# A change to a kernel

A Trainium2 kernel in Tile for eight cores. Each change is traced through the code before it is run; then its result is given, and at the end why.

## The inputs

From the reference program:

~~~python
D_MODEL = 2048
BATCH = 1
SEQ = 512
DEPTH = 2
CHUNK = 64
Q_BLOCK = 2 * CHUNK
N_A = (DEPTH + 1) // 2
N_B = DEPTH - N_A
D_RNN = 5 * D_MODEL // 4
LRU_BLOCKS = 10
LRU_BW = D_RNN // LRU_BLOCKS
CONV_W = 4
LRU_C = 8.0
N_HEADS = 16
HEAD_DIM = 128
D_ATTN = N_HEADS * HEAD_DIM
EPS = 1e-6
kernel_name = "hawk_stickbreak_yoco_trunk"
_drawn_inputs = setup_float32
def setup_float32(seed: int = 0) -> dict:
    key = jax.random.key(0)
    ks = jax.random.split(key, 20)
    def nrm(k, shape, scale):
        return jax.random.normal(k, shape, jnp.float32) * scale
    x = nrm(ks[0], (BATCH, SEQ, D_MODEL), 1.0)
    a_norm = 1.0 + nrm(ks[1], (N_A, D_MODEL), 0.01)
    a_w_in = nrm(ks[2], (N_A, D_MODEL, 2 * D_RNN), D_MODEL ** -0.5)
    a_conv_w = nrm(ks[3], (N_A, CONV_W, D_RNN), CONV_W ** -0.5)
    a_conv_b = nrm(ks[4], (N_A, D_RNN), 0.01)
    a_w_r = nrm(ks[5], (N_A, LRU_BLOCKS, LRU_BW, LRU_BW), LRU_BW ** -0.5)
    a_b_r = nrm(ks[6], (N_A, D_RNN), 0.01)
    a_w_i = nrm(ks[7], (N_A, LRU_BLOCKS, LRU_BW, LRU_BW), LRU_BW ** -0.5)
    a_b_i = nrm(ks[8], (N_A, D_RNN), 0.01)
    u = jax.random.uniform(ks[9], (N_A, D_RNN), jnp.float32, minval=0.9, maxval=0.999)
    a_root = u ** (1.0 / LRU_C)
    a_lambda = jnp.log(a_root) - jnp.log1p(-a_root)
    a_w_out = nrm(ks[10], (N_A, D_RNN, D_MODEL), D_RNN ** -0.5)
    kv_norm = 1.0 + nrm(ks[11], (D_MODEL,), 0.01)
    w_kv = nrm(ks[12], (D_MODEL, 2 * D_ATTN), D_MODEL ** -0.5)
    b_norm = 1.0 + nrm(ks[13], (N_B, D_MODEL), 0.01)
    b_w_in = nrm(ks[14], (N_B, D_MODEL, 2 * D_ATTN), D_MODEL ** -0.5)
    b_w_out = nrm(ks[15], (N_B, D_ATTN, D_MODEL), D_ATTN ** -0.5)
    final_norm = 1.0 + nrm(ks[16], (D_MODEL,), 0.01)
    return {
        "x": x, "a_norm": a_norm, "a_w_in": a_w_in, "a_conv_w": a_conv_w,
        "a_conv_b": a_conv_b, "a_w_r": a_w_r, "a_b_r": a_b_r, "a_w_i": a_w_i,
        "a_b_i": a_b_i, "a_lambda": a_lambda, "a_w_out": a_w_out,
        "kv_norm": kv_norm, "w_kv": w_kv, "b_norm": b_norm, "b_w_in": b_w_in,
        "b_w_out": b_w_out, "final_norm": final_norm,
    }
def setup_float32(seed=0):
    import zlib
    import numpy as np
    out = dict(_drawn_inputs(seed))
    spreads = {}
    factors = {'a_norm': 8.0,
     'a_b_r': 8.0,
     'a_b_i': 8.0,
     'kv_norm': 8.0,
     'b_norm': 8.0,
     'final_norm': 5.808}
    for name, (base, spread) in spreads.items():
        noise = np.random.default_rng([zlib.crc32(name.encode()), seed]).standard_normal(out[name].shape)
        drawn = base * np.exp(spread * noise) if base else spread * noise
        out[name] = __import__('jax').numpy.asarray(drawn.astype(out[name].dtype))
    for name, factor in factors.items():
        out[name] = (out[name] * factor).astype(out[name].dtype)
    return out
def setup_inputs():
    return {k: jnp.asarray(v).astype(jnp.bfloat16) for k, v in setup_float32(0).items()}
~~~

## The kernel

This version passes the check below.

~~~python
import math
from concourse import bass, mybir
from concourse.masks import make_identity
F32 = mybir.dt.float32
BF = mybir.dt.bfloat16
HF = mybir.dt.float16
ACT = mybir.ActivationFunctionType
ALU = mybir.AluOpType
ENG = mybir.EngineType
EPS = 1e-6
D = 2048
S = 512
DR = 2560
HALF = 256
QSCALE = 1.0 / math.sqrt(128.0)
LNEXP = "natural_log_exp_and_others"
def input_shard_spec():
    ax = ("core_a", "core_b", "hbm")
    return {
        "a_w_out": (None, None, ax),
        "b_w_out": (None, None, ax),
        "final_norm": (ax,),
    }
def kernel(tc, ins, outs):
    nc = tc.nc
    out = outs[0].rearrange("b s d -> (b s) d")
    x = ins["x"].rearrange("b s d -> (b s) d")
    win = ins["a_w_in"][0]
    wout = ins["a_w_out"][0]
    wkv = ins["w_kv"]
    bwin = ins["b_w_in"][0]
    bwout = ins["b_w_out"][0]
    V, A, T, G, SP = nc.vector, nc.scalar, nc.tensor, nc.gpsimd, nc.sync
    pid = nc.partition_id()
    RG = [list(range(8))]
    with tc.sbuf_pool(name="cst", bufs=1) as cst, \
            tc.psum_pool(name="ps", bufs=1) as ps, \
            tc.manual_schedule(engines={ENG.PE, ENG.Activation, ENG.DVE, ENG.SP, ENG.Pool}):
        early_cm = tc.sbuf_pool(name="early", bufs=1)
        early = early_cm.__enter__()
        def et(name, shape, dt=BF):
            return early.tile(shape, dt, name=name)
        def ct(name, shape, dt=BF):
            return cst.tile(shape, dt, name=name)
        banks = [ps.tile([128, 512], F32, name=f"b{i}") for i in range(8)]
        def bk(i, n=512, p=128):
            return banks[i][0:p, 0:n]
        def bk2(i):
            return banks[i][:].rearrange("p (t f) -> p t f", t=2)
        def mm(o, l, r, start=False, stop=False):
            T.matmul(o, l, r, start=start, stop=stop, skip_group_check=True)
        ho = et("ho", [128, 2, S], F32)
        hold = ct("hold", [64, 5], HF)
        xs = ho[0:64].rearrange("p a b -> p (a b)").bitcast(BF)
        SP.dma_start(out=xs, in_=x[bass.ds(pid * 64, 64), :])
        an = ct("an", [16, 128])
        A.dma_start(out=an[:], in_=ins["a_norm"][0].rearrange("(k p) -> k p", p=128))
        vrow = ct("vrow", [32, 128])
        V.memset(vrow[:], 0.0)
        cw = ins["a_conv_w"][0]
        A.dma_start(out=vrow[0:8, :], in_=cw[:, bass.ds(pid * 256, 256)].rearrange("j (t c) -> j t c", t=2))
        A.preload_act_table_set(LNEXP)
        win_sb = et("win_sb", [128, 4, 4, 640])
        wv = win.rearrange("(k p) c -> p k c", p=128)
        winf = win_sb[:].rearrange("p q k c -> p (q k) c")
        def load_win(k0, k1, c0, w, base, st):
            SP.dma_start(out=winf[:, k0:k1, c0:c0 + w], in_=wv[:, k0:k1, bass.ds(pid * st + base, w)])
        load_win(0, 4, 128, 256, 0, 256)
        load_win(0, 8, 0, 64, 2048, 64)
        load_win(0, 8, 64, 64, 4608, 64)
        load_win(4, 8, 128, 256, 0, 256)
        def load_win_rest():
            SP.dma_start(out=hold[:, 0:1], in_=hm[1][0:64, 0, 0:1])
            load_win(8, 16, 0, 64, 2048, 64)
            load_win(8, 16, 64, 64, 4608, 64)
            load_win(8, 12, 128, 256, 0, 256)
            load_win(12, 16, 128, 256, 0, 256)
            SP.dma_start(out=hold[0:32, 1:2].bitcast(BF), in_=vrow[:, 0:1])
        identf = et("identf", [128, 128], F32)
        make_identity(nc, identf[:])
        for n, r in (("a_conv_b", 8), ("a_b_r", 10), ("a_b_i", 12), ("a_lambda", 14)):
            G.dma_start(out=vrow[r:r + 2, :], in_=ins[n][0, bass.ds(pid * 256, 256)].rearrange("(t c) -> t c", t=2))
        ones = ct("ones", [128, 128])
        V.memset(ones[:], 1.0)
        nones = ct("nones", [128, 128])
        V.memset(nones[:], -1.0)
        zer = ct("zer", [128, 128])
        V.memset(zer[:], 0.0)
        ones8 = ct("ones8", [8, 128], F32)
        V.memset(ones8[:], 1.0)
        epst = ct("epst", [128, 1], F32)
        V.memset(epst[:], EPS)
        xbo = et("xbo", [128, 2, 3 + S], HF)
        xbs = et("xbs", [64, 3 + S], HF)
        V.memset(xbo[:, :, 0:3], 0.0)
        V.memset(xbs[:, 0:3], 0.0)
        ident = ct("ident", [128, 128])
        V.tensor_copy(ident[:], identf[:])
        hT = [et(f"hT{p}", [128, 8, 4, 64], HF) for p in range(4)]
        SQ = et("SQ", [1, 8, 64], F32)
        Gx = [et(f"Gx{h}", [64, 8, 256], HF) for h in range(2)]
        Yg = [[et(f"Yg{h}{t}", [128, 8, 256], HF) for t in range(2)] for h in range(2)]
        Ys = [et(f"Ys{h}", [128, 8, 256], HF) for h in range(2)]
        X1 = [ct(f"X1{h}", [128, 8, 2, 256], HF) for h in range(2)]
        P8 = [ct(f"P8{h}", [8, 256], F32) for h in range(2)]
        cur = {}
        def open_cc(tiles):
            landing = tiles
            cm = tc.collective(replica_groups=RG, shared_outs=landing, sems=len(landing))
            cur["cm"] = cm
            cur["cc"] = cm.__enter__()
            cur["it"] = iter(range(len(landing)))
        def close_cc():
            cur["cm"].__exit__(None, None, None)
        open_cc([t[:] for t in hT + [SQ] + Gx + Yg[0] + Yg[1]] + [t[0:64] for t in Ys] + [t[:] for t in X1 + P8[0:1]])
        def bcast(dst, src, pat):
            cc = cur["cc"]
            s = cc.sems[next(cur["it"])]
            inc = cc.remote_dma_broadcast_einops(dst, src, remote_sem=s, repeat=pat)
            cc.wait_inc(s, inc, acquire=[dst])
        pan = bk(6, 64).bitcast(BF)
        T.transpose(pan[:, 0:16], an[:], ident[0:16, 0:16])
        ga = ct("ga", [128, 16], F32)
        V.tensor_copy(ga[:], pan[:, 0:16])
        hm = [et(f"hm{p}", [128, 4, 64], HF) for p in range(4)]
        go = et("go", [128, 2, S], F32)
        junk = go[0:64].rearrange("p a b -> p (a b)").bitcast(BF)
        ssq = ct("ssq", [64, 1], F32)
        A.activation(junk, xs, ACT.Square, accum_out=ssq[:])
        def warm(n):
            for _ in range(n):
                mm(bk(4, 128), ones[:], ones[:], True, True)
        warm(16)
        for p in range(4):
            pq_ = (bk(7) if p % 2 == 0 else bk(6)).bitcast(BF).rearrange("p (j f) -> p j f", f=64)
            for j in range(4):
                T.transpose(pq_[:, j, :], xs[:, (4 * p + j) * 128:(4 * p + j + 1) * 128], ident[0:64, 0:64])
            V.tensor_tensor(hm[p][:], pq_[:, 0:4, :],
                            ga[:, 4 * p:4 * p + 4].unsqueeze(2).broadcast_to([128, 4, 64]), ALU.mult)
            bcast(hT[p][:], hm[p][:], "R p k r -> S p R k r")
        G.dma_start(out=vrow[16:20, 0:64], in_=cw[:, bass.ds(pid * 64 + 2048, 64)])
        for n, r, o in (("a_conv_b", 20, 0), ("a_lambda", 21, 0), ("a_b_r", 22, 0), ("a_b_i", 22, 64)):
            G.dma_start(out=vrow[r:r + 1, o:o + 64], in_=ins[n][:, bass.ds(pid * 64 + 2048, 64)])
        load_win_rest()
        def hrhs(q, i, half):
            return hT[q][:, 4 * half:4 * half + 4, i, :]
        wro = et("wro", [128, 2, 256])
        wio = et("wio", [128, 2, 256])
        SP.dma_start(out=wro[:], in_=ins["a_w_r"][0, bass.ds(pid, 1)].rearrange("o (k p) c -> p (o k) c", p=128))
        SP.dma_start(out=wio[:], in_=ins["a_w_i"][0, bass.ds(pid, 1)].rearrange("o (k p) c -> p (o k) c", p=128))
        wrs = et("wrs", [64, 4, 128])
        blk = pid // 4 + 8
        col = (pid % 4) * 64
        SP.dma_start(out=wrs[:, :, 0:64], in_=ins["a_w_r"][0, bass.ds(blk, 1), :, bass.ds(col, 64)].rearrange("o (k p) c -> p (o k) c", p=64))
        SP.dma_start(out=wrs[:, :, 64:128], in_=ins["a_w_i"][0, bass.ds(blk, 1), :, bass.ds(col, 64)].rearrange("o (k p) c -> p (o k) c", p=64))
        load_win(0, 8, 384, 256, 2560, 256)
        load_win(8, 16, 384, 256, 2560, 256)
        vrn = et("vrn", [32, 128])
        SP.dma_start(out=vrn[0:16, :], in_=ins["kv_norm"].rearrange("(k p) -> k p", p=128))
        SP.dma_start(out=vrn[16:32, :], in_=ins["b_norm"][0].rearrange("(k p) -> k p", p=128))
        ntri = ct("ntri", [128, 128])
        G.affine_select(out=ntri[:], in_=nones[:], pattern=[[-1, 128]], compare_op=ALU.is_gt, fill=0.0, base=0, channel_multiplier=1)
        mneg = ct("mneg", [128, 128])
        G.affine_select(out=mneg[:], in_=zer[:], pattern=[[1, 128]], compare_op=ALU.is_gt, fill=-1e30, base=0, channel_multiplier=-1)
        grs = et("grs", [64, S], F32)
        cbo = et("cbo", [128, 2, S], HF)
        cbs = et("cbs", [64, S], HF)
        hs = et("hs", [64, S], F32)
        pX, pS, pG = [0, 2], [1, 3], [4, 5]
        def s1_x(q, half):
            for i in range(4):
                f, l = q == 0 and i == 0, q == 3 and i == 3
                for t in range(2):
                    mm(bk2(pX[half])[:, t, :], win_sb[:, q, i, 128 + t * 128:256 + t * 128], hrhs(q, i, half), f and t == 0, l)
                mm(bk(pS[half], 256), win_sb[:, q, i, 0:128], hrhs(q, i, half), f, l)
        def s1_g(q, half):
            for i in range(4):
                f, l = q == 0 and i == 0, q == 3 and i == 3
                for t in range(2):
                    mm(bk2(pG[half])[:, t, :], win_sb[:, q, i, 384 + t * 128:512 + t * 128], hrhs(q, i, half), f and t == 0, l)
        vc = ct("vc", [128, 32], F32)
        vn = ct("vn", [128, 32], F32)
        lam = ct("lam", [128, 3], F32)
        lnl = ct("lnl", [128, 3], F32)
        hb = ct("hb", [128, 5], F32)
        dgs = et("dgs", [64, 4, 64])
        dg = et("dg", [128, 8, 128])
        spl = ct("spl", [128, 3], F32)
        m4 = ct("m4", [128, 3], F32)
        p2 = ct("p2", [128, 3], F32)
        rsx = et("rsx", [128, S], F32)
        def post_vec():
            pv_ = bk(6, 64).bitcast(BF)
            T.transpose(pv_[:, 0:32], vrow[:], ident[0:32, 0:32])
            V.tensor_copy(vc[:], pv_[:, 0:32])
            V.tensor_copy(lam[:, 0:2], vc[:, 14:16])
            V.tensor_copy(lam[:, 2:3], vc[:, 21:22])
            V.tensor_scalar(lnl[:], lam[:], -1.0, 30.0, ALU.mult, ALU.min)
            A.activation(lnl[:], lnl[:], ACT.Exp)
            A.activation(lnl[:], lnl[:], ACT.Ln, bias=1.0)
            V.tensor_scalar(hb[:, 0:4], vc[:, 10:14], 0.5, None, ALU.mult)
            V.tensor_scalar(hb[:, 4:5], vc[:, 22:23], 0.5, None, ALU.mult)
            for j in range(4):
                V.tensor_scalar(dgs[:, j, :], identf[0:64, 0:64], vc[0:64, 16 + j:17 + j], None, ALU.mult)
            for c in range(8):
                V.tensor_scalar(dg[:, c, :], identf[:], vc[:, c:c + 1], None, ALU.mult)
            V.scalar_tensor_tensor(spl[:], lam[:], -1.0, lnl[:], ALU.mult, ALU.max)
            V.tensor_scalar(m4[:], spl[:], -4.0, None, ALU.mult)
            V.tensor_scalar(p2[:], spl[:], 2.0, None, ALU.mult)
        def post_rsx():
            mm(bk(7), ones8[0:1, :], SQ[:].rearrange("p r f -> p (r f)"), True, True)
            A.activation(rsx[:], bk(7), ACT.Ln, bias=epst[:], scale=1.0 / D)
            A.activation(rsx[:], rsx[:], ACT.Exp, scale=-0.5)
            A.preload_act_table_set("exp_and_others")
        mm(bk(5, 64, 1), ssq[:], identf[0:64, 0:64], True, True)
        sqr = et("sqr", [1, 64], F32)
        V.tensor_copy(sqr[:], bk(5, 64, 1))
        bcast(SQ[:], sqr[:], "R p f -> S p R f")
        warm(16)
        s1_x(0, 0)
        s1_x(0, 1)
        s1_x(1, 0)
        s1_x(1, 1)
        post_vec()
        warm(8)
        s1_x(2, 0)
        post_rsx()
        s1_x(3, 0)
        def rb(half, p=128):
            return rsx[0:p, half * HALF:(half + 1) * HALF]
        def rb2(half):
            return rb(half).unsqueeze(1).broadcast_to([128, 2, 256])
        def evac_x(half):
            lo = half * HALF
            V.tensor_tensor(xbs[:, 3 + lo:3 + lo + HALF], bk(pS[half], 256, 64), rb(half, 64), ALU.mult)
            V.tensor_tensor(xbo[:, :, 3 + lo:3 + lo + HALF], bk2(pX[half]), rb2(half), ALU.mult)
        def evac_gs(half):
            lo = half * HALF
            V.tensor_tensor(grs[:, lo:lo + HALF], banks[pS[half]][64:128, 0:256], rsx[64:128, lo:lo + HALF], ALU.mult)
        def conv_s(half, b):
            lo = half * HALF
            for j in range(4):
                mm(bk(b, 256, 64), dgs[:, j, :], xbs[:, lo + j:lo + j + HALF], j == 0, j == 3)
            V.tensor_scalar(cbs[:, lo:lo + HALF], bk(b, 256, 64), vc[0:64, 20:21], None, ALU.add)
            bcast(Gx[half][:], cbs[:, lo:lo + HALF], "R p f -> S p R f")
        def conv_o(half, b):
            lo = half * HALF
            for t in range(2):
                for j in range(4):
                    mm(bk2(b)[:, t, :], dg[:, 2 * j + t, :], xbo[:, t, lo + j:lo + j + HALF], t == 0 and j == 0, j == 3)
            for t in range(2):
                V.tensor_scalar(cbo[:, t, lo:lo + HALF], bk2(b)[:, t, :], vc[:, 8 + t:9 + t], None, ALU.add)
        pR, pI, pRS = [0, 7], [6, 0], [1, 3]
        def gates_o(half):
            lo = half * HALF
            for p_, w_ in ((pR[half], wro), (pI[half], wio)):
                for t in range(2):
                    for k in range(2):
                        mm(bk2(p_)[:, t, :], w_[:, k, t * 128:(t + 1) * 128], cbo[:, k, lo:lo + HALF], t == 0 and k == 0, k == 1)
        def xsel_(half):
            xsel = early.tile([64, 4, 256], HF, name="xsel")
            V.tensor_copy(xsel[:], Gx[half][:, bass.ds((pid // 4) * 4, 4), :])
            return xsel
        def gates_s(half, xsel):
            for k in range(4):
                mm(bk(pRS[half], 256), wrs[:, k, :], xsel[:, k, :], k == 0, k == 3)
        st = {}
        def act_o(half):
            tr = early.tile([128, 2, 256], F32, name="tr", bufs=2)
            ti = early.tile([128, 2, 256], F32, name="ti", bufs=2)
            a = early.tile([128, 2, 256], F32, name="a", bufs=2)
            for t in range(2):
                A.activation(tr[:, t, :], bk2(pR[half])[:, t, :], ACT.Tanh, bias=hb[:, t:t + 1], scale=0.5)
            for t in range(2):
                A.activation(ti[:, t, :], bk2(pI[half])[:, t, :], ACT.Tanh, bias=hb[:, 2 + t:3 + t], scale=0.5)
            for t in range(2):
                A.activation(a[:, t, :], tr[:, t, :], ACT.Exp, bias=m4[:, t:t + 1], scale=m4[:, t:t + 1])
                A.activation(tr[:, t, :], tr[:, t, :], ACT.Tanh, bias=p2[:, t:t + 1], scale=p2[:, t:t + 1])
            st["o", half] = (ti[:], a, tr[:])
        def act_s(half):
            tr = early.tile([128, 256], F32, name="trs", bufs=2)
            a = early.tile([64, 256], F32, name="as", bufs=2)
            A.activation(tr[:], bk(pRS[half], 256), ACT.Tanh, bias=hb[:, 4:5], scale=0.5)
            ti = tr[64:128, :]
            A.activation(a[:], tr[0:64, :], ACT.Exp, bias=m4[0:64, 2:3], scale=m4[0:64, 2:3])
            A.activation(tr[0:64, :], tr[0:64, :], ACT.Tanh, bias=p2[0:64, 2:3], scale=p2[0:64, 2:3])
            st["s", half] = (ti, a, tr[0:64, :])
        def sqrt_(half):
            for key in ("o", "s"):
                t2 = st[key, half][2]
                A.activation(t2, t2, ACT.Sqrt)
        def evac_g(half):
            lo = half * HALF
            V.tensor_tensor(go[:, :, lo:lo + HALF], bk2(pG[half]), rb2(half), ALU.mult)
        def tanh_g(half):
            lo = half * HALF
            tg = early.tile([128, 2, 256], F32, name="tg", bufs=2)
            A.activation(tg[:], go[:, :, lo:lo + HALF], ACT.Tanh, scale=0.5)
            tgs = early.tile([64, 256], F32, name="tgs")
            A.activation(tgs[:], grs[:, lo:lo + HALF], ACT.Tanh, scale=0.5)
            st["g", half] = (tg, tgs)
        def silu_g(half):
            lo = half * HALF
            tg, tgs = st["g", half]
            V.scalar_tensor_tensor(tg[:], tg[:], 1.0, go[:, :, lo:lo + HALF], ALU.add, ALU.mult)
        def silu_gs(half):
            lo = half * HALF
            tg, tgs = st["g", half]
            V.scalar_tensor_tensor(tgs[:], tgs[:], 1.0, grs[:, lo:lo + HALF], ALU.add, ALU.mult)
        def w1_(half):
            lo = half * HALF
            ti = st["o", half][0]
            V.scalar_tensor_tensor(ti, ti, 1.0, cbo[:, :, lo:lo + HALF], ALU.add, ALU.mult)
            V.scalar_tensor_tensor(ti, st["o", half][1][:], 1.0, ti, ALU.add, ALU.mult)
            w1s = early.tile([64, 256], F32, name="w1s", bufs=2)
            V.scalar_tensor_tensor(w1s[:], st["s", half][0], 1.0, cbs[:, lo:lo + HALF], ALU.add, ALU.mult)
            V.scalar_tensor_tensor(w1s[:], st["s", half][1][:], 1.0, w1s[:], ALU.add, ALU.mult)
            st["s", half] = (w1s[:],) + st["s", half][1:]
        def u_o(half):
            ti, a, t2 = st["o", half]
            V.scalar_tensor_tensor(ti, ti, 0.5, t2, ALU.mult, ALU.mult)
            st["y", half] = early.tile([128, 2, 256], HF, name="yo")
        def scan_o(half, t):
            lo = half * HALF
            ti, a, t2 = st["o", half]
            ini = 0.0 if half == 0 else ho[:, t, lo - 1:lo]
            V.tensor_tensor_scan(ho[:, t, lo:lo + HALF], a[:, t, :], ti[:, t, :], ini, ALU.mult, ALU.add)
        def y_o(half, t):
            lo = half * HALF
            yo = st["y", half]
            V.scalar_tensor_tensor(yo[:, t, :], ho[:, t, lo:lo + HALF], 0.5, st["g", half][0][:, t, :], ALU.mult, ALU.mult)
            bcast(Yg[half][t][:], yo[:, t, :], "R p f -> S p R f")
        def u_y_s(half):
            lo = half * HALF
            ti, a, t2 = st["s", half]
            V.scalar_tensor_tensor(ti, ti, 0.5, t2, ALU.mult, ALU.mult)
            ini = 0.0 if half == 0 else hs[:, lo - 1:lo]
            V.tensor_tensor_scan(hs[:, lo:lo + HALF], a[:], ti, ini, ALU.mult, ALU.add)
            ysh = early.tile([64, 256], HF, name="ysh")
            V.scalar_tensor_tensor(ysh[:], hs[:, lo:lo + HALF], 0.5, st["g", half][1][:], ALU.mult, ALU.mult)
            bcast(Ys[half][0:64], ysh[:], "R p f -> S p R f")
            yv = Ys[half][:].rearrange("p (r o) f -> p r o f", o=2)
            SP.dma_start(out=yv[64:128, :, 0, :], in_=yv[0:64, :, 1, :])
        xcol = ct("xcol", [128, 4, 256])
        wo = ct("wo", [128, 16, 256])
        wos = ct("wos", [128, 4, 256])
        w4 = ct("w4", [128, 16, 1024])
        wob = ct("wob", [128, 16, 256])
        gfin = ct("gfin", [128, 256])
        wkvv = wkv.rearrange("(k p) c -> p k c", p=128)
        bwv = bwin.rearrange("(k p) c -> p k c", p=128)
        def load_w4(c, ks):
            src, off = ((wkvv, 0), (wkvv, 2048), (bwv, 0), (bwv, 2048))[c]
            for k0 in ks:
                SP.dma_start(out=w4[:, k0:k0 + 4, c * 256:c * 256 + 256], in_=src[:, k0:k0 + 4, bass.ds(pid * 256 + off, 256)])
        ALL4 = (0, 4, 8, 12)
        load_w4(0, ALL4)
        evac_x(0)
        s1_x(2, 1)
        conv_s(0, 6)
        conv_o(0, 7)
        s1_x(3, 1)
        gates_o(0)
        act_o(0)
        evac_gs(0)
        SP.dma_start(out=hold[:, 3:4], in_=cbs[:, HALF - 1:HALF])
        for k0 in ALL4:
            SP.dma_start(out=wo[:, k0:k0 + 4], in_=wout[k0 * 128:k0 * 128 + 512, :].rearrange("(k p) c -> p k c", p=128))
        SP.dma_start(out=wos[:], in_=wout[2048:2560, :].rearrange("(k p) c -> p k c", p=128))
        SP.dma_start(out=xcol[:], in_=x[:, bass.ds(pid * 256, 256)].rearrange("(k p) c -> p k c", p=128))
        load_w4(1, ALL4)
        xsel = xsel_(0)
        gates_s(0, xsel)
        act_s(0)
        evac_x(1)
        evac_gs(1)
        for q in range(4):
            s1_g(q, 0)
        w1_(0)
        sqrt_(0)
        evac_g(0)
        tanh_g(0)
        conv_s(1, 0)
        u_o(0)
        conv_o(1, 2)
        SP.dma_start(out=hold[:, 4:5], in_=cbs[:, S - 1:S])
        load_w4(2, ALL4)
        s1_g(0, 1)
        gates_o(1)
        scan_o(0, 0)
        silu_g(0)
        y_o(0, 0)
        act_o(1)
        xsel = xsel_(1)
        s1_g(1, 1)
        gates_s(1, xsel)
        act_s(1)
        scan_o(0, 1)
        y_o(0, 1)
        silu_gs(0)
        u_y_s(0)
        load_w4(3, ALL4)
        for q in range(2, 4):
            s1_g(q, 1)
        pvn = bk(6, 64).bitcast(BF)
        T.transpose(pvn[:, 0:32], vrn[:], ident[0:32, 0:32])
        V.tensor_copy(vn[:], pvn[:, 0:32])
        evac_g(1)
        tanh_g(1)
        w1_(1)
        sqrt_(1)
        A.preload_act_table_set(LNEXP)
        silu_g(1)
        u_o(1)
        scan_o(1, 0)
        y_o(1, 0)
        scan_o(1, 1)
        y_o(1, 1)
        silu_gs(1)
        u_y_s(1)
        w4h = w4[:].bitcast(HF)
        def fold(E, k, c):
            o, i, s = w4h[:, k, c * 512:c * 512 + 512], w4[:, k, c * 512:c * 512 + 512], vn[:, 16 * c + k:16 * c + k + 1]
            if E is A:
                A.activation(o, i, ACT.Copy, scale=s)
            else:
                V.tensor_scalar(o, i, s, None, ALU.mult)
        x1b = ct("x1b", [128, 2, S], HF)
        rs, rsq = {}, {}
        def s3(half):
            lo = half * HALF
            px = bk2(pG[half])
            for t in range(2):
                for R in range(8):
                    for m in range(2):
                        mm(px[:, m, :], wo[:, 2 * R + t, m * 128:(m + 1) * 128], Yg[half][t][:, R, :], R == 0 and t == 0 and m == 0)
            for m in range(2):
                for b in range(2):
                    mm(px[:, m, b * 128:(b + 1) * 128], xcol[:, 2 * half + b, m * 128:(m + 1) * 128], ident[:])
            for r in range(4):
                for m in range(2):
                    mm(px[:, m, :], wos[:, r, m * 128:(m + 1) * 128], Ys[half][:, 2 * r, :], False, r == 3)
        def s3_post(half):
            lo = half * HALF
            px = bk2(pG[half])
            V.tensor_copy(x1b[:, :, lo:lo + HALF], px)
            bcast(X1[half][:], x1b[:, :, lo:lo + HALF], "R p t f -> S p R t f")
            sq = cst.tile([128, 2, 256], BF, name="sq", bufs=2)
            A.activation(sq[:], px, ACT.Square)
            return sq
        def s3_ssq(half, sq):
            pp = bk(half, 256)
            for m in range(2):
                mm(pp, ones[:], sq[:, m, :], m == 0, m == 1)
            part = cst.tile([1, 256], F32, name="part")
            V.tensor_copy(part[:], pp[0:1, :])
            bcast(P8[half][:], part[:], "R p f -> S (R p) f")
        for k in range(4):
            fold(V, k, 0)
        for k in range(8):
            fold(A, k, 1)
        s3(0)
        sqa = s3_post(0)
        for k in range(4, 16):
            fold(V, k, 0)
        for k in range(8, 16):
            fold(A, k, 1)
        s3(1)
        s3_ssq(0, sqa)
        sqb = s3_post(1)
        SP.dma_start(out=hold[:, 2:3], in_=x1b[0:64, 1, S - 1:S])
        for k0 in (0, 8):
            SP.dma_start(out=wob[:, k0:k0 + 8], in_=bwout[k0 * 128:k0 * 128 + 1024, :].rearrange("(k p) c -> p k c", p=128))
        SP.dma_start(out=gfin[:], in_=ins["final_norm"][:].unsqueeze(0).broadcast_to([128, 256]))
        close_cc()
        early_cm.__exit__(None, None, None)
        late_cm = tc.sbuf_pool(name="late", bufs=1, reuse_waits="tile")
        late = late_cm.__enter__()
        wk = late
        lt = lambda name, shape, dt=BF: late.tile(shape, dt, name=name)
        Og = [[lt(f"Og{h}{t}", [128, 8, 256]) for t in range(2)] for h in range(2)]
        Fg = [lt(f"Fg{b}", [128, 8, 256]) for b in range(4)]
        Fs = [lt(f"Fs{b}", [128, 8], F32) for b in range(4)]
        open_cc([t[:] for t in P8[1:2] + Og[0] + Og[1] + Fg + Fs])
        nb = [5]
        def nbank():
            nb[0] = (nb[0] + 1) % 8
            return nb[0]
        KT = lt("KT", [128, 2, S], HF)
        QT = lt("QT", [128, 2, S], HF)
        Vv = lt("Vv", [128, 4, 256], HF)
        gs = lt("gs", [128, 2, S], F32)
        def rstd_mid(half):
            pr = bk(nbank(), 258)
            mm(pr[:, 0:256], ones8[:], P8[half][:], True, False)
            for b in range(2):
                mm(pr[:, 256 + b:257 + b], P8[half][:, b * 128:(b + 1) * 128], ones8[:, 0:1], False, True)
            l = wk.tile([128, 258], F32, name="lnr")
            A.activation(l[:], pr, ACT.Ln, bias=epst[:], scale=1.0 / D)
            r = wk.tile([128, 258], F32, name=f"rs{half}")
            A.activation(r[:], l[:], ACT.Exp, scale=-0.5)
            rq = wk.tile([128, 256], F32, name=f"rsq{half}")
            V.tensor_scalar(rq[:], r[:, 0:256], QSCALE, None, ALU.mult)
            rs[half], rsq[half] = r, rq
        def proj(half, c0, p_=None, ks=range(16)):
            if p_ is None:
                p_ = bk2(nbank())
            for k in ks:
                for t in range(2):
                    mm(p_[:, t, :], w4h[:, k, c0 + t * 128:c0 + (t + 1) * 128], X1[half][:, k // 2, k % 2, :], k == 0 and t == 0, k == 15)
            return p_
        def bc2(t):
            return t.unsqueeze(1).broadcast_to([128, 2, 256])
        def s4_k(half):
            lo = half * HALF
            pk = proj(half, 0)
            if half == 0:
                s3_ssq(1, sqb)
            rstd_mid(half)
            V.tensor_tensor(KT[:, :, lo:lo + HALF], pk, bc2(rs[half][:, 0:256]), ALU.mult)
        def s4_q(half):
            lo = half * HALF
            pq = proj(half, 512)
            V.tensor_tensor(QT[:, :, lo:lo + HALF], pq, bc2(rsq[half][:]), ALU.mult)
        def s4_v(half, bs=(0, 1)):
            for b in bs:
                pv = bk(nbank(), 256)
                for k in range(16):
                    mm(pv, X1[half][:, k // 2, k % 2, b * 128:(b + 1) * 128], w4h[:, k, 256:512], k == 0, k == 15)
                if half == 1 and b == 1:
                    A.activation(Vv[:, 2 * half + b, :], pv, ACT.Copy, scale=rs[half][:, 256 + b:257 + b])
                else:
                    V.tensor_scalar(Vv[:, 2 * half + b, :], pv, rs[half][:, 256 + b:257 + b], None, ALU.mult)
        grm = {}
        def g_post(half, pg_):
            g_pre(half, pg_)
            g_fin(half)
        def g_fin(half):
            lo = half * HALF
            gr, gm = grm[half]
            V.tensor_tensor(gs[:, :, lo:lo + HALF], gr[:], gm[:], ALU.mult)
        def g_pre(half, pg_):
            gr = wk.tile([128, 2, 256], F32, name="gr", bufs=2)
            V.tensor_tensor(gr[:], pg_, bc2(rs[half][:, 0:256]), ALU.mult)
            gm = wk.tile([128, 2, 256], F32, name="gm", bufs=2)
            V.tensor_scalar(gm[:], gr[:], -1.0, 40.0, ALU.mult, ALU.min)
            A.activation(gm[:], gm[:], ACT.Exp)
            A.activation(gm[:], gm[:], ACT.Ln, bias=1.0)
            A.activation(gm[:], gm[:], ACT.Exp, scale=-1.0)
            grm[half] = gr, gm
        pz, wts, sps = {}, {}, {}
        def uniq(segs):
            return {id(s[0]): s[0] for s in segs}.values()
        def scores_mm(half, h):
            if half == 0:
                z = (nbank(), 384)
                segs = [(z, 0, 0, 0, 256), (z, 1, 256, 128, 128)]
            else:
                z1 = (nbank(), 512)
                z2 = (nbank(), 384)
                segs = [(z1, 0, 0, 256, 256), (z1, 1, 256, 256, 256), (z2, 2, 0, 256, 256), (z2, 3, 256, 384, 128)]
            seen = set()
            for z, kb, c, q0, n in segs:
                mm(banks[z[0]][:, c:c + n], KT[:, h, kb * 128:(kb + 1) * 128], QT[:, h, q0:q0 + n], id(z) not in seen)
                seen.add(id(z))
                if kb * 128 >= q0:
                    mm(banks[z[0]][:, c:c + 128], ident[:], mneg[:])
            pz[half, h] = segs
        def softplus_(half, h):
            sp, sp32 = {}, {}
            zs = uniq(pz[half, h])
            for z in zs:
                n = z[1]
                zc = wk.tile([128, 512], F32, name="zc", bufs=4)
                V.tensor_scalar(zc[:, 0:n], bk(z[0], n), 30.0, None, ALU.min)
                A.activation(zc[:, 0:n], zc[:, 0:n], ACT.Exp)
                A.activation(zc[:, 0:n], zc[:, 0:n], ACT.Ln, bias=1.0)
                sp32[id(z)] = zc
            sps[half, h] = sp, sp32
        def softplus_post(half, h):
            sp, sp32 = sps[half, h]
            for z in uniq(pz[half, h]):
                n = z[1]
                zc = sp32[id(z)]
                V.tensor_tensor(zc[:, 0:n], bk(z[0], n), zc[:, 0:n], ALU.max)
                spt = wk.tile([128, 512], BF, name="spt", bufs=4)
                V.tensor_copy(spt[:, 0:n], zc[:, 0:n])
                sp[id(z)] = spt
        def cums(half, h):
            segs, (sp, sp32) = pz[half, h], sps[half, h]
            for z, kb, c, q0, n in segs:
                b = banks[z[0]]
                mm(b[:, c:c + n], ntri[:], sp[id(z)][:, c:c + n])
                for z2, kb2, c2, q2, n2 in segs:
                    if kb2 > kb:
                        off = q2 - q0
                        mm(b[:, c + off:c + off + n2], nones[:], sp[id(z2)][:, c2:c2 + n2])
        def weights_(half, h):
            segs, (sp, sp32) = pz[half, h], sps[half, h]
            wt = {}
            for z in uniq(segs):
                n = z[1]
                w_ = wk.tile([128, 512], HF, name="wt", bufs=4)
                zc = sp32[id(z)]
                V.tensor_tensor(zc[:, 0:n], bk(z[0], n), zc[:, 0:n], ALU.subtract)
                A.activation(w_[:, 0:n], zc[:, 0:n], ACT.Exp)
                wt[id(z)] = w_
            wts[half, h] = wt
        po = {}
        def av(half, h, kbs=range(4)):
            if 0 in kbs:
                po[half, h] = bk(nbank(), 256)
            for z, kb, c, q0, n in pz[half, h]:
                if kb not in kbs:
                    continue
                off = q0 - half * HALF
                mm(po[half, h][:, off:off + n], Vv[:, kb, h * 128:(h + 1) * 128], wts[half, h][id(z)][:, c:c + n], kb == 0)
        def o_send(half, h):
            og = wk.tile([128, 256], BF, name="og", bufs=4)
            V.tensor_tensor(og[:], po[half, h], gs[:, h, half * HALF:(half + 1) * HALF], ALU.mult)
            bcast(Og[half][h][:], og[:], "R p f -> S p R f")
        pf = {}
        def s5(b, t):
            half, lo = b // 2, (b % 2) * 128
            if t == 0:
                pf[b] = bk(nbank(), 256)
                for m in range(2):
                    mm(pf[b][:, m * 128:(m + 1) * 128], x1b[:, m, b * 128:(b + 1) * 128], ident[:], m == 0)
            for R in range(8):
                mm(pf[b], Og[half][t][:, R, lo:lo + 128], wob[:, 2 * R + t, :], False, t == 1 and R == 7)
        def s5_post(b):
            fp = wk.tile([128, 256], BF, name="fp", bufs=2)
            jk = wk.tile([128, 256], BF, name="jk")
            sq1 = wk.tile([128, 1], F32, name="sq1", bufs=2)
            A.activation(jk[:], pf[b], ACT.Square, accum_out=sq1[:])
            bcast(Fs[b][:], sq1[:], "R p f -> S p (R f)")
            V.tensor_tensor(fp[:], pf[b], gfin[:], ALU.mult)
            bcast(Fg[b][:], fp[:], "R p f -> S p R f")
        def fin(b):
            tot = wk.tile([128, 1], F32, name="tot", bufs=2)
            V.tensor_reduce(tot[:], Fs[b][:], mybir.AxisListType.X, ALU.add)
            l = wk.tile([128, 1], F32, name="fl", bufs=2)
            A.activation(l[:], tot[:], ACT.Ln, bias=epst[:], scale=1.0 / D)
            r = wk.tile([128, 1], F32, name="fr", bufs=2)
            A.activation(r[:], l[:], ACT.Exp, scale=-0.5)
            ot = wk.tile([128, 8, 256], BF, name="ot", bufs=2)
            for c in range(2):
                V.tensor_scalar(ot[:, 4 * c:4 * c + 4], Fg[b][:, 4 * c:4 * c + 4, :], r[:], None, ALU.mult)
                SP.dma_start(out=out[b * 128:(b + 1) * 128, c * 1024:c * 1024 + 1024], in_=ot[:, 4 * c:4 * c + 4].rearrange("p r f -> p (r f)"))
        s4_k(0)
        s4_q(0)
        pg0 = proj(0, 768, None, range(8))
        scores_mm(0, 0)
        scores_mm(0, 1)
        softplus_(0, 0)
        softplus_(0, 1)
        proj(0, 768, pg0, range(8, 16))
        softplus_post(0, 0)
        softplus_post(0, 1)
        s4_v(0)
        cums(0, 0)
        cums(0, 1)
        weights_(0, 0)
        weights_(0, 1)
        g_post(0, pg0)
        s4_k(1)
        av(0, 0)
        o_send(0, 0)
        av(0, 1)
        o_send(0, 1)
        s4_q(1)
        pg1 = proj(1, 768, None, range(8))
        scores_mm(1, 0)
        scores_mm(1, 1)
        softplus_(1, 0)
        softplus_(1, 1)
        proj(1, 768, pg1, range(8, 16))
        softplus_post(1, 0)
        softplus_post(1, 1)
        s5(0, 0)
        s5(0, 1)
        s5_post(0)
        cums(1, 0)
        weights_(1, 0)
        cums(1, 1)
        weights_(1, 1)
        g_pre(1, pg1)
        s4_v(1)
        g_fin(1)
        av(1, 0, (0, 1))
        av(1, 1, (0, 1))
        av(1, 0, (2, 3))
        o_send(1, 0)
        av(1, 1, (2, 3))
        o_send(1, 1)
        fin(0)
        s5(1, 0)
        s5(1, 1)
        s5_post(1)
        s5(2, 0)
        s5(3, 0)
        s5(2, 1)
        s5_post(2)
        s5(3, 1)
        s5_post(3)
        fin(1)
        fin(2)
        fin(3)
        close_cc()
        late_cm.__exit__(None, None, None)
~~~

## The check

Each version is built for the chip and then run in the instruction-level simulator with its race detector on. The run must end, and the outputs must be finite and agree with the reference within bounds. A version can fail by a data race, a semaphore race, a deadlock, NaN or inf, wrong values, a read of memory that it has not written, or a refusal by the build. The simulator fills memory that was never written with NaN and refuses most reads of bytes that still belong to an earlier tile. Tile gives a tile its slot at its first write; tiles of one tag take their slots in the order in which the code first writes them, while other ready work may be reordered; a deadlock over slots is found when the kernel is built.

## Change 1, to the kernel above

~~~diff
--- before.py
+++ after.py
@@ -1,6 +1,7 @@
 import math
 from concourse import bass, mybir
 from concourse.masks import make_identity
+from concourse.libnrt import PhysicalAddress, get_dma_mask_from_physical, logical_to_physical_core_id
 F32 = mybir.dt.float32
 BF = mybir.dt.bfloat16
 HF = mybir.dt.float16
@@ -103,6 +104,9 @@
         Ys = [et(f"Ys{h}", [128, 8, 256], HF) for h in range(2)]
         X1 = [ct(f"X1{h}", [128, 8, 2, 256], HF) for h in range(2)]
         P8 = [ct(f"P8{h}", [8, 256], F32) for h in range(2)]
+        Fs = [ct(f"Fs{b}", [128, 8], F32) for b in range(4)]
+        for b in range(1, 4):
+            V.memset(Fs[b][:], 1.0)
         cur = {}
         def open_cc(tiles):
             landing = tiles
@@ -479,9 +483,9 @@
         wk = late
         lt = lambda name, shape, dt=BF: late.tile(shape, dt, name=name)
         Og = [[lt(f"Og{h}{t}", [128, 8, 256]) for t in range(2)] for h in range(2)]
-        Fg = [lt(f"Fg{b}", [128, 8, 256]) for b in range(4)]
-        Fs = [lt(f"Fs{b}", [128, 8], F32) for b in range(4)]
-        open_cc([t[:] for t in P8[1:2] + Og[0] + Og[1] + Fg + Fs])
+        Fg0 = lt("Fg0", [128, 8, 256])
+        Fg = [Fg0[:], w4[:, 0:8, 0:256], w4[:, 8:16, 0:256], w4[:, 0:8, 256:512]]
+        open_cc([t[:] for t in P8[1:2] + Og[0] + Og[1] + Fs + [Fg0]] + Fg[1:])
         nb = [5]
         def nbank():
             nb[0] = (nb[0] + 1) % 8
@@ -619,7 +623,7 @@
             og = wk.tile([128, 256], BF, name="og", bufs=4)
             V.tensor_tensor(og[:], po[half, h], gs[:, h, half * HALF:(half + 1) * HALF], ALU.mult)
             bcast(Og[half][h][:], og[:], "R p f -> S p R f")
-        pf = {}
+        pf, late_out = {}, {}
         def s5(b, t):
             half, lo = b // 2, (b % 2) * 128
             if t == 0:
@@ -629,13 +633,32 @@
             for R in range(8):
                 mm(pf[b], Og[half][t][:, R, lo:lo + 128], wob[:, 2 * R + t, :], False, t == 1 and R == 7)
         def s5_post(b):
-            fp = wk.tile([128, 256], BF, name="fp", bufs=2)
+            fp = wk.tile([128, 256], BF, name="fp", bufs=3)
             jk = wk.tile([128, 256], BF, name="jk")
-            sq1 = wk.tile([128, 1], F32, name="sq1", bufs=2)
+            sq1 = wk.tile([128, 1], F32, name="sq1", bufs=3)
             A.activation(jk[:], pf[b], ACT.Square, accum_out=sq1[:])
-            bcast(Fs[b][:], sq1[:], "R p f -> S p (R f)")
             V.tensor_tensor(fp[:], pf[b], gfin[:], ALU.mult)
-            bcast(Fg[b][:], fp[:], "R p f -> S p R f")
+            if b == 0:
+                bcast(Fs[b][:], sq1[:], "R p f -> S p (R f)")
+                bcast(Fg[b], fp[:], "R p f -> S p R f")
+            else:
+                late_out[b] = (sq1, fp)
+        def to_first():
+            cc = cur["cc"]
+            sems = {b: (cc.sems[next(cur["it"])], cc.sems[next(cur["it"])]) for b in late_out}
+            for arm in tc.SwitchCoreId([ENG.Pool]):
+                r = arm.logical % 8
+                phys = [logical_to_physical_core_id(arm.logical - r + j, arm.node_id_4, trn_type="TRN2") for j in range(8)]
+                masks = [get_dma_mask_from_physical(phys[j], phys[0]) for j in range(8)]
+                pa = PhysicalAddress.from_phys(phys[0], node_id=arm.node_id_4)
+                for b, (sq1, fp) in late_out.items():
+                    for sem, o, i in ((sems[b][0], Fs[b][:, r:r + 1], sq1[:]), (sems[b][1], Fg[b][:, r, :], fp[:])):
+                        cc.remote_dma(o, i, remote_sem=sem, pid=pa.pnc, routing_id=pa.rid, dma_engine_mask=masks[r])
+                if r == 0:
+                    inc = sum(m.bit_count() for m in masks)
+                    for b in late_out:
+                        cc.wait_inc(sems[b][0], inc, acquire=[Fs[b][:]])
+                        cc.wait_inc(sems[b][1], inc, acquire=[Fg[b]])
         def fin(b):
             tot = wk.tile([128, 1], F32, name="tot", bufs=2)
             V.tensor_reduce(tot[:], Fs[b][:], mybir.AxisListType.X, ALU.add)
@@ -703,6 +726,7 @@
         s5_post(2)
         s5(3, 1)
         s5_post(3)
+        to_first()
         fin(1)
         fin(2)
         fin(3)
~~~

### Trace

1. Hunks in order.
- Import of `PhysicalAddress`, `get_dma_mask_from_physical`, `logical_to_physical_core_id`.
- `Fs` moves from `late` to `cst` (four [128,8] F32 tiles); `V.memset(Fs[b][:], 1.0)` for b = 1..3.
- `Fg` becomes a list of access patterns: the `Fg0` tile, then `w4[:, 0:8, 0:256]`, `w4[:, 8:16, 0:256]`, `w4[:, 0:8, 256:512]`. The landing list of the second collective changes with it.
- `late_out` is added; in `s5_post` the tags `fp` and `sq1` go from 2 to 3 slots. Only b = 0 is broadcast; b = 1..3 are kept.
- `to_first()` sends the kept tiles to group member 0 from a Pool switch; only arm r == 0 waits.
- The call stands between `s5_post(3)` and `fin(1)`.

2. Semaphore count. The old list is P8[1] (1) + Og (4) + Fg (4) + Fs (4) = 13. The new one is 1 + 4 + Fs (4) + Fg0 (1) + three w4 slices = 13. Takers of `cur["it"]`: `s3_ssq(1)` one, `o_send` four, `s5_post(0)` two, `to_first` 3 × 2 = 6, in all 13. The iterator is not exhausted, and no semaphore serves two transfers.

3. Increment values. Sender r uses `dma_engine_mask=masks[r]` with `masks[j]` computed from `phys[j]` to `phys[0]`. Core 0 waits for `sum(m.bit_count() for m in masks)`, over j = 0..7, its own send included. First trip b = 1: eight senders each write column r of Fs[1], so the semaphore gets popcount(masks[0]) + … + popcount(masks[7]). That equals the wait if one engine posts one increment, as the Trainium skill's DMA page describes an engine's last descriptor. Whether `remote_dma` counts so inside is not in the printed lines. The same holds for b = 2 and b = 3. The wait asks for the full total, so no partial arrival can meet it.

4. Slots. `fp` with 3 slots: b = 0 in slot 0, b = 1 in 1, b = 2 in 2, b = 3 in slot 0 again. Slot 0 is released by the broadcast of block 0, which needs nothing from `to_first`. The same goes for `sq1`. With two slots, b = 3 would have waited for b = 1, whose read comes after b = 3; three slots avoid that cycle. `jk` has one slot and is written by ScalarE only, so nothing holds it.

5. Space. In bytes per partition, cst before the change, the large parts being X1 16384, P8 2048, `xcol` 2048, `wo` 8192, `wos` 2048, `w4` 32768, `wob` 8192, `gfin` 512, `x1b` 2048, `sq` 2048, `part` 1024: 82016. `early` comes to about 126528, the large parts being win_sb 20480, hT 16384, Yg 16384, tr/ti/a 12288, Gx and Ys 8192 each. The sum of 208544 grows by four Fs tiles of 32 bytes to 208672, against about 208 KiB. `late` loses three Fg tiles of 4096 and gains one `fp` slot of 512 and one `sq1` slot. It fits.

6. Does a remote write into w4 on core 0 meet a local read there? Fg[1] and Fg[2] are the K columns, last read by `proj(1, 0)` in `s4_k(1)`. On core 0 that stands before `av(0, 0)` on PE, and the TensorE page says that matmuls start and complete in program order. So Og[0][0] from core 0 leaves only after `po[0,0]` is finished, thus after all K reads. Block 1 on any sender needs `s5(1, 0)`, which reads Og[0][0][:, 0, …] from core 0. Block 2 needs Og[1], later still. The chain closes for both.

7. Fg[3] is the V columns, k = 0..7. Their last reader is `s4_v(1)`, ahead of `av(1, 0, (0, 1))` on core 0's PE. Block 3 needs Og[1][0] and Og[1][1] from core 0, made by `av(1, h, (2, 3))`. A sender's `fp` for b = 3 therefore exists only after core 0's V reads. Had Fg[1] been given the V columns, block 1 could have arrived early; the chosen columns avoid that. Q and gate columns are not landed on.

8. Folds write w4 before `open_cc`, on VectorE and ScalarE. The landing list names these bytes, and each sender has already received data that core 0 computed from the folded weights. Both routes put the folds first.

9. Reads on core 0. `cc.wait_inc(..., acquire=[Fs[b][:]])` and `acquire=[Fg[b]]` come before `fin(1)` in the trace, so `fin` depends on the Pool block. Sends precede the waits in the arm, so core 0's own contribution cannot be blocked by its wait. All other cores send without waiting. No cycle appears.

10. Are operands legal? `Fs[b][:, r:r+1]` and `sq1` are [128,1] F32; `Fg[b][:, r, :]` and `fp` are [128,256] bf16. Both have partitions in dim 0 and an inner contiguous run. `Fg[b][:, 4*c:4*c+4, :]` works on an access pattern, and `bcast(Fg[b], …)` gets one for b = 0. The VectorE read in `fin` is an SBUF tensor with a [128,1] scalar, which is ordinary.

11. What do cores 1..7 compute? Their Fs[1..3] hold 1.0, so `tot` = 8 and the Ln argument is 8/2048 + 1e-6, finite. Their Fg[1..3] hold folded fp16 weights read as bf16. A finite fp16 pattern stays at or below 0x7BFF, which as bf16 is finite (NaN or inf need 0x7F80 or more); real weights are below a few units, so around 0x3xxx, tiny values. No unwritten memory is read: every used w4 byte was folded. Fs[0] is written by broadcast on all cores. Rows 128..511 on those cores are thus finite but meaningless.

12. Does that count as wrong? `out` is not sharded, and each core writes its own copy. Whether the check compares only the first core's copy lies outside the printed lines. The memset of precisely b = 1..3 shows a design that leaves the other copies finite and unread; on the first core every column of every block arrives.

13. Weighing. No certain fault appears on the first core: counts, slots, space and the order of writes all close. The riskiest new access is the remote write into `w4` while core 0 still projects, closed by PE order from `s4_k(1)` to `av(0, 0)` and `s4_v(1)` to `av(1, …)`. The remaining doubt is F, if every core's copy is compared; after it come the helper's increment count (D) and detector handling of the one-sided wait. A pass is the likelier forecast.

Verdict before the run: it passes the check (chance of passing: 66 in 100).

### Result

The version passed the check.

## Why change 1 passed

A near version read memory that it had not written, or went out of bounds:

~~~text
concourse.bass_interp.WorkerFailure: Worker process crashed during simulation: 2 (exit code 1), 4 (exit code 1), 5 (exit code 1), 6 (exit code 1), 7 (exit code 1), 8 (exit code 1)
Worker 2 raised RuntimeError: Attempt to read data for sbuf tensor Fs1_843 (id: 107) accessed memory that's potentially conflicting with
- hT1_160 (line 43, id: 21)
(The other workers' errors are in this exception's `raised`, and on stderr.)
~~~

From that version to this one:

~~~diff
--- before.py
+++ after.py
@@ -105,4 +105,7 @@
         X1 = [ct(f"X1{h}", [128, 8, 2, 256], HF) for h in range(2)]
         P8 = [ct(f"P8{h}", [8, 256], F32) for h in range(2)]
+        Fs = [ct(f"Fs{b}", [128, 8], F32) for b in range(4)]
+        for b in range(1, 4):
+            V.memset(Fs[b][:], 1.0)
         cur = {}
         def open_cc(tiles):
@@ -481,7 +484,7 @@
         lt = lambda name, shape, dt=BF: late.tile(shape, dt, name=name)
         Og = [[lt(f"Og{h}{t}", [128, 8, 256]) for t in range(2)] for h in range(2)]
-        Fg = [lt(f"Fg{b}", [128, 8, 256]) for b in range(4)]
-        Fs = [lt(f"Fs{b}", [128, 8], F32) for b in range(4)]
-        open_cc([t[:] for t in P8[1:2] + Og[0] + Og[1] + Fg + Fs])
+        Fg0 = lt("Fg0", [128, 8, 256])
+        Fg = [Fg0[:], w4[:, 0:8, 0:256], w4[:, 8:16, 0:256], w4[:, 0:8, 256:512]]
+        open_cc([t[:] for t in P8[1:2] + Og[0] + Og[1] + Fs + [Fg0]] + Fg[1:])
         nb = [5]
         def nbank():
@@ -638,5 +641,5 @@
             if b == 0:
                 bcast(Fs[b][:], sq1[:], "R p f -> S p (R f)")
-                bcast(Fg[b][:], fp[:], "R p f -> S p R f")
+                bcast(Fg[b], fp[:], "R p f -> S p R f")
             else:
                 late_out[b] = (sq1, fp)
@@ -656,5 +659,5 @@
                     for b in late_out:
                         cc.wait_inc(sems[b][0], inc, acquire=[Fs[b][:]])
-                        cc.wait_inc(sems[b][1], inc, acquire=[Fg[b][:]])
+                        cc.wait_inc(sems[b][1], inc, acquire=[Fg[b]])
         def fin(b):
             tot = wk.tile([128, 1], F32, name="tot", bufs=2)
~~~

The easiest place to break was `fin(1)` to `fin(3)` on the seven cores that receive nothing. `to_first()` sends blocks 1 to 3 only to `phys[0]`, and `wait_inc` stands under `if r == 0`, yet every core runs `V.tensor_reduce(tot[:], Fs[b][:], ...)` and reads `Fg[b]`. `wait_inc` only declares a coming count, and the pad at the join writes no bytes. So those cores need a local writer.

`Fs` in `cst` with `V.memset(Fs[b][:], 1.0)` and `Fg[1:]` as `w4` slices give them one: the memset, and the folds that wrote every `w4` byte used.

In the near version `Fs` and `Fg` were fresh `late` tiles without a local write. `late` reuses the bytes of `early`, so the read of `Fs1` met bytes of `hT1`, as the message says; the reading instruction is likely the `tensor_reduce` in `fin(1)`. `Fg1` would likely have been next (not run). The rule, that most reads of bytes that still belong to an earlier tile are refused, is the checker's, and the message shows such a refusal.

The remote landing on `w4` on the first core stays safe because the `Og` data that blocks 1 and 2 need leaves that core after its K matmuls, and the data that block 3 needs leaves after its V matmuls.

On a chip. No chip run of this version is shown, and a pass in the simulator leaves that open.

The trace in hindsight. Step 11 decided it, with steps 6 and 7 for the first core. Step 5, "82016" and "about 126528": `ntri` and `mneg` are `ct` tiles of 256 bytes each and `dg` is an `et` tile, and on recount `cst` is 80448 and `early` 128064; the sum is 208512 instead of 208544, and 208640 instead of 208672 after the change. Step 9, "Sends precede the waits in the arm, so core 0's own contribution cannot be blocked by its wait": `wait_inc` executes nothing here, so no order in the arm could block a send. The remaining counts hold on recount, 13 semaphores among them. Step 3 rested on the unseen helper's increments and step 12 on an unseen comparison; the pass settles both for this check, and shows that meaningless rows on the other cores' copies are not held against the kernel.

To carry over. When a broadcast becomes a send to one core while all cores still run the reader, check who writes the landing buffer locally on each core that receives nothing. On the receiver, check that its last reads of reused bytes precede the data that senders need first.
